# A change to a kernel

A Trainium2 kernel in Tile. Each change is traced through the code before it is run; then its result is given, and at the end why.

## The inputs

From the reference program:

~~~python
D_MODEL = 1024
BATCH = 1
SEQ = 256
DEPTH = 2
GRID_W = 64
CTX_LEN = 256
A_WIDTH = 512
A_GROUPS = 4
CHUNK = 128
MLA_HEADS = 8
QK_NOPE = 64
QK_ROPE = 32
V_DIM = 64
Q_RANK = 256
KV_RANK = 128
ROPE_BASE = 10000.0
Q_BLOCK = 128
C_WIDTH = 512
C_BLOCKS = 8
C_BLOCK_W = C_WIDTH // C_BLOCKS
CONV_W = 4
CONV_LEFT = 2
LRU_C = 8.0
N_BRANCH = 3
BRANCH_W = 512
OFF_AU = 0
OFF_AV = OFF_AU + A_WIDTH
OFF_CQ = OFF_AV + A_WIDTH
OFF_CKV = OFF_CQ + Q_RANK
OFF_KR = OFF_CKV + KV_RANK
OFF_CX = OFF_KR + QK_ROPE
OFF_CG = OFF_CX + C_WIDTH
OFF_GATE = OFF_CG + C_WIDTH
N_IN = OFF_GATE + N_BRANCH * D_MODEL
N_EXPERTS = 16
N_GROUPS = 4
EXPERTS_PER_GROUP = N_EXPERTS // N_GROUPS
TOP_K = 2
D_EXPERT = 512
ROUTED_SCALE = 2.5
EPS = 1e-6
kernel_name = 'hybrid_gated_mixer_moe_trunk'
~~~

The reference program's inputs, by name, type and shape:

~~~text
x: float32 [1, 256, 1024]
c: float32 [1, 1024]
ctx: float32 [1, 256, 1024]
c_ctx: float32 [1024]
w_ada: float32 [2, 1024, 6144]
b_ada: float32 [2, 6144]
w_in: float32 [2, 1024, 5536]
a_ln_g: float32 [2, 512]
a_ln_b: float32 [2, 512]
w_s: float32 [2, 4, 128, 128]
b_s: float32 [2, 4, 128]
q_norm_g: float32 [2, 256]
w_uq: float32 [2, 256, 768]
kv_norm_g: float32 [2, 128]
w_ukv: float32 [2, 128, 1024]
conv_w: float32 [2, 4, 512]
conv_b: float32 [2, 512]
w_r: float32 [2, 2, 8, 64, 64]
b_r: float32 [2, 2, 512]
w_i: float32 [2, 2, 8, 64, 64]
b_i: float32 [2, 2, 512]
lru_lambda: float32 [2, 2, 512]
w_br: float32 [2, 3, 512, 1024]
w_o: float32 [2, 1024, 1024]
ln1_g: float32 [2, 1024]
ln1_b: float32 [2, 1024]
w_router: float32 [1024, 16]
router_bias: float32 [16]
w_gate: float32 [2, 16, 1024, 512]
w_up: float32 [2, 16, 1024, 512]
w_down: float32 [2, 16, 512, 1024]
ln2_g: float32 [2, 1024]
ln2_b: float32 [2, 1024]
~~~

## The kernel

This version passes the check below. Parts that the changes do not touch are left out, as marked.

~~~python
import math
from contextlib import ExitStack
import numpy as np
import concourse.bass as bass
import concourse.tile as tile
from concourse import mybir
from concourse.bass import ds
import concourse._compat as _compat
def _quiet(msg, *args, **kwargs):
    pass
_compat.warn_once_per_call_stack = _quiet
_compat.log.warn_once_per_call_stack = _quiet
# ... lines 13 to 16 left out
F = mybir.dt.float32
FR = mybir.dt.float32r
# ... lines 19 to 27 left out
D = 1024
NL = 2
EPS = 1e-6
ALPHA = (2.0 * NL) ** 0.25
SCALE = 96.0 ** -0.5
BIG = 1.0e30
NE = 16
NPG = 8
NPBS = (8,8)
RES = (6, 0)
# ... lines 38 to 44 stand in the diff
RATE = ((1, 1, 1), (1, 1, 1))
KA = (3, 3)
KL = 0
OK = 5
WOS = (3,0)
WPB = (2, 2)
SEQ = ("W","WWX")
NBADA = 2
FQ = 14
BCE = 1
# ... lines 55 to 68 left out
C_CONVW, C_CONVB, C_BR, C_BI, C_LAM, C_QG, C_KVG, C_BS, NCOL = 0, 16, 20, 28, 36, 44, 46, 47, 51
# ... lines 70 to 76 left out
def build(tc, I, out, dbg=None):
# ... lines 78 to 80 left out
def _body(ctx, tc, nc, I, out, dbg):
    P = ctx.enter_context(tc.tile_pool(name="P", bufs=1))
    PG = ctx.enter_context(tc.tile_pool(name="PG", bufs=NPG))
    XP = ctx.enter_context(tc.tile_pool(name="XP", bufs=8))
    PS = ctx.enter_context(tc.tile_pool(name="PS", bufs=4, space=PSUM))
    DR = ctx.enter_context(tc.tile_pool(name="DR", bufs=1, space=DRAM))
    ctx.enter_context(tc.manual_schedule())
# ... lines 88 to 91 left out
    def acc():
        return PS.tile([128, 512], F, tag="acc", name="acc", bufs=4)
    def sd():
        return PS.tile([128, 512], F, tag="sd", name="sd", bufs=4)
    def page(dt=F):
        return PG.tile([128, 2048], dt, tag="pg", name="pg")
    def xtile(dt=F):
        return XP.tile([128, 512], dt, tag="x", name="x")
    rt = P.tile([128, 10, 64], F, name="rt")
    jp = rt[:, 0:2, :].rearrange("p a b -> p (a b)").bitcast(I32)
    pool.iota(jp, pattern=[[1, 128]], base=0, channel_multiplier=-1)
    ident = P.tile([128, 128], F, name="ident")
    dve.tensor_scalar(ident, jp, 0.0, None, op0=ALU.is_equal)
    tri = P.tile([128, 128], BF, name="tri")
    dve.tensor_scalar(tri, jp, 0.0, None, op0=ALU.is_gt)
    ones = P.tile([128, 128], BF, name="ones")
    dve.memset(ones, 1.0)
    mhalf = P.tile([128, 8], F, name="mhalf")
    dve.memset(mhalf, -0.5)
    cond = P.tile([128, 8, 32], F, name="cond")
    dve.memset(cond, 0.0)
    craw = P.tile([128, 8, 2], F, name="craw")
    act.dma_start(craw, I["cond"])
    act.activation(cond[:, :, 0:2], craw, AF.Silu)
    wrt = P.tile([128, 8, 16], F, name="wrt")
    rbias = P.tile([128, 16], F, name="rbias")
    rope = P.tile([128, 256], F, name="rope")
    ramp = P.tile([128, 2, 16], F, name="ramp")
# ... lines 120 to 123 left out
    io = P.tile([128, 512], mybir.dt.int16, name="io")
    pool.iota(io, pattern=[[1, 512]], base=0, channel_multiplier=0)
    low = P.tile([128, 4, 4], F, name="low")
# ... lines 127 to 129 left out
    modc = P.tile([128, 2, 2, 8], F, name="modc")
    modb = P.tile([128, 4, 2, 128], F, name="modb")
    moda = P.tile([128, 2, 2, 128], F, name="moda")
    pick = P.tile([128, 2, 4], F, name="pick")
# ... lines 134 to 138 left out
    ys = DR.tile([2560, D], F, name="ys")
# ... lines 140 to 155 left out
    def load_bias(l, i, h):
        bt = P.tile([128, 128], F, tag="bada", name="bada", bufs=NBADA)
        pool.dma_start(bt, I["bada"][l, i, h])
        return bt
    def ada_fin(l, i, h, ps, bt, K2=None, tag="st"):
# ... lines 161 to 164 left out
        mt = K2.tile([128, 128], F, tag=tag, name="mt")
        dve.tensor_tensor(mt, ps[:, :128], bt, op=ALU.add)
        pt = sd()
# ... lines 168 to 171 left out
    def norm_stats(srcs, key, K2):
        n = len(srcs)
        st = P.tile([128, n, 6], F, tag="bst", name="bst", bufs=2)
        for a, s in enumerate(srcs):
            dve.bn_stats(st[:, a, :], s)
        mv = P.tile([128, 4], F, tag="mv", name="mv", bufs=4)
# ... lines 178 to 206 left out
    for l in range(NL):
# ... lines 208 to 216 left out
        for ch, n in zip(HEADS[l], ADAS[l]):
            o += [("in", ch)] + [ada.pop(0) for _ in range(n)]
# ... lines 219 to 243 left out
    def load_cols(l):
        cols = P.tile([128, NCOL], F, tag="cols", name="cols")
        pool.dma_start(cols, I["cols"][l])
        return cols
    def recurrence_cols(cols):
        lc = P.tile([128, 6, 8], F, tag="lc", name="lc")
        lam = cols[:, C_LAM:C_LAM + 8]
# ... lines 251 to 266 left out
        dve.tensor_scalar(lc[:, 4], cols[:, C_BR:C_BR + 8], 0.5, None, op0=ALU.mult)
        dve.tensor_scalar(lc[:, 5], cols[:, C_BI:C_BI + 8], 0.5, None, op0=ALU.mult)
        return lc
    X = {}
    H = {}
    def h_pages():
        for n in ("hi", "lo"):
            H[n] = [page(FR).rearrange("p (k t) -> p k t", k=4) for _ in range(2)]
    for l in range(NL):
        first = l == 0
        tiles = (0, 1, 2, 3) if first else (2, 3)
# ... lines 278 to 280 left out
        if not first:
            cols, lc = nextcols
        lnv = P.tile([128, 4, 2, 128], F, tag="lnv", name="lnv")
        if not first:
            pool.dma_start(lnv, I["lnv"][l])
        mixctx = ExitStack()
        WP = mixctx.enter_context(tc.tile_pool(name=f"W_{l}", bufs=WPB[l], reuse_waits="tile"))
        if first:
            h_pages()
        hhi, hlo = H["hi"], H["lo"]
        aux = {}
        def fetch(nm):
            for n in (range(6) if nm == "b" else (6,)):
                aux[n] = k2("aux")
# ... lines 295 to 300 stand in the diff
            hi, lo = tiles or [WP.tile([128, 2, 512], FR, tag="w" + nm, name="w" + nm) for nm in ("hi", "lo")]
            act.activation(hi, raw, AF.Copy)
            dve.tensor_tensor(lo, raw, hi.bitcast(F), op=ALU.subtract)
            return [(hi[:, k], lo[:, k]) for k in range(2)]
        def split_halves(raw):
            t = [(xtile(FR), xtile(FR)) for _ in range(2)]
            for k, (hi, lo) in enumerate(t):
                act.activation(hi, raw[:, k], AF.Copy)
                dve.tensor_tensor(lo, raw[:, k], hi.bitcast(F), op=ALU.subtract)
            return t
# ... lines 311 to 319 left out
        def h_tok(k, i, s=None):
            s = s or slice(128 * i, 128 * i + 128)
            return hhi[k // 4][:, k % 4, s], hlo[k // 4][:, k % 4, s]
        def in_units(ch, idx, evac, channel_major=False, width=lambda i: slice(0, 512)):
            us = []
            state = {}
            for p in range(4):
# ... lines 327 to 333 left out
                def mm(p=p):
                    w = state.pop(p)
                    if p == 0:
                        state["ps"] = [acc() for _ in idx]
                    for n, i in enumerate(idx):
                        ps = state["ps"][n]
                        for kk in range(2):
                            k = 2 * p + kk
                            hi, lo = w[kk]
                            if channel_major:
                                s = slice(128 * i, 128 * i + 128)
                                a, b = (hi[:, s], lo[:, s]), h_tok(k, None, width(i))
                            else:
                                a, b = h_tok(k, i), (hi[:, width(i)], lo[:, width(i)])
# ... lines 348 to 353 left out
        def br_units(kb, n, evac):
            us = []
            state = {}
            for p in range(2):
# ... lines 358 to 360 left out
                def mm(p=p):
                    need(ORDERS[l][kb])
                    w = state.pop(p)
                    if p == 0:
                        state["ps"] = [acc() for _ in tiles]
                    for a, i in enumerate(tiles):
                        ps = state["ps"][a]
                        s = slice(128 * a, 128 * a + 128)
# ... lines 369 to 397 left out
                g = [g for g in gens if flag in g[2]][0]
                step(g)
        def advance():
            for g in list(gens):
                credit[g[0]] = credit.get(g[0], 0) + g[3]
                while credit[g[0]] >= 1:
                    credit[g[0]] -= 1
                    if g not in gens or not step(g):
                        break
        NT = 128 * T
# ... lines 408 to 414 stand in the diff
            act.activation(cg[i][:, :NT], ps[:, qs], AF.Gelu_apprx_tanh)
        def gen_c():
            xc = {}
            for c in range(4):
                x3 = cx[c].rearrange("p (s t) -> p s t", s=2)
                t = k2("xc")
                t3 = t.rearrange("p (s t) -> p s t", s=2)
                w = [cols[:, C_CONVW + 4 * c + k:C_CONVW + 4 * c + k + 1] for k in range(4)]
                dve.tensor_scalar(t, cx[c], w[2], cols[:, C_CONVB + c:C_CONVB + c + 1], op0=ALU.mult, op1=ALU.add)
                for k, o, i in ((0, slice(2, 256), slice(0, 254)), (1, slice(1, 256), slice(0, 255)),
                                (3, slice(0, 255), slice(1, 256))):
                    dve.scalar_tensor_tensor(t3[:, :, o], x3[:, :, i], w[k], t3[:, :, o], op0=ALU.mult, op1=ALU.add)
                xc[c] = t
# ... lines 428 to 434 stand in the diff
                        pr, pi = sd(), sd()
                        pe.matmul(pr, wbd[2 * d][:, 128 * c:128 * c + 128], xc[c], start=True, stop=True)
                        pe.matmul(pi, wbd[2 * d + 1][:, 128 * c:128 * c + 128], xc[c], start=True, stop=True)
                        S[c], G[c], A[c] = k2("S"), k2("G"), k2("A")
                        act.activation(S[c], pr, AF.Tanh, scale=0.5, bias=lc[:, 4, q:q + 1])
                        act.activation(G[c], pi, AF.Tanh, scale=0.5, bias=lc[:, 5, q:q + 1])
                        act.activation(A[c], S[c], AF.Exp, scale=lc[:, 3, q:q + 1], bias=lc[:, 3, q:q + 1])
                        act.activation(S[c], S[c], AF.Tanh, scale=lc[:, 2, q:q + 1], bias=lc[:, 2, q:q + 1])
                        dve.scalar_tensor_tensor(G[c], G[c], 1.0, xc[c], op0=ALU.add, op1=ALU.mult)
                        a2 = k2("a2")
# ... lines 445 to 447 left out
                    for c in cc:
                        act.activation(S[c], S[c], AF.Sqrt, scale=0.25)
                    for c in cc:
                        dve.tensor_tensor(G[c], G[c], S[c], op=ALU.mult)
                        if d == 0:
                            dve.tensor_tensor_scan(S[c], A[c], G[c], 0.0, op0=ALU.mult, op1=ALU.add)
                            rec[c] = S[c]
                        else:
                            dve.tensor_tensor_scan(S[c][:, 255::-1], A[c][:, 255::-1], G[c][:, 255::-1], 0.0,
                                                   op0=ALU.mult, op1=ALU.add)
                            dve.tensor_tensor_scan(S[c][:, 511:255:-1], A[c][:, 511:255:-1], G[c][:, 511:255:-1],
                                                   S[c][:, 0:1], op0=ALU.mult, op1=ALU.add)
                            dve.tensor_tensor(S[c][:, qs], S[c][:, qs], rec[c][:, qs], op=ALU.add)
                            dve.tensor_tensor(cg[c][:, :NT], cg[c][:, :NT], S[c][:, qs], op=ALU.mult)
                        yield
            ysplit[YC] = []
            for c in range(4):
                hi, lo = k2("yhi", FR), k2("ylo", FR)
                act.activation(hi[:, :NT], cg[c][:, :NT], AF.Copy)
                dve.tensor_tensor(lo[:, :NT], cg[c][:, :NT], hi[:, :NT].bitcast(F), op=ALU.subtract)
                ysplit[YC].append((hi, lo))
                if first:
                    dump(f"yc{c}", cg[c])
            done.add(YC)
        u, v = {}, {}
        ln_bc = {}
        def ev_au(n, i, ps):
            u[i] = k2("u")
            act.activation(u[i], ps, AF.Gelu_apprx_tanh)
        def ev_av(n, i, ps):
            v[i] = k2("v")
            act.activation(v[i], ps, AF.Gelu_apprx_tanh)
        def gen_a():
            gb, bb = k2("lnb"), k2("lnb")
            bcast(gb, row_bc(I["a_ln_g"], l * 512, 512))
            bcast(bb, row_bc(I["a_ln_b"], l * 512, 512))
            for i in tiles:
                mv = norm_stats([v[i]], None, K2)
# ... lines 486 to 490 left out
                for g in range(4):
                    s = slice(128 * g, 128 * g + 128)
                    pe.matmul(mx[:, s], aux[6][:, s], v[i][:, s], start=True, stop=True)
                for g in range(4):
                    s = slice(128 * g, 128 * g + 128)
                    dve.scalar_tensor_tensor(u[i][:, s], mx[:, s], cols[:, C_BS + g:C_BS + g + 1], u[i][:, s],
                                             op0=ALU.add, op1=ALU.mult)
                yield
            ysplit[YA] = []
            for g in range(4):
                pt = sd()
                for a, i in enumerate(tiles):
                    pe.transpose(pt[:, 128 * a:128 * a + 128], u[i][:, 128 * g:128 * g + 128], ident)
                hi, lo = k2("yhi", FR), k2("ylo", FR)
                act.activation(hi[:, :NT], pt[:, :NT], AF.Copy)
                dve.tensor_tensor(lo[:, :NT], pt[:, :NT], hi[:, :NT].bitcast(F), op=ALU.subtract)
                ysplit[YA].append((hi, lo))
                yield
            if first:
                for i in range(4):
                    dump(f"ya{i}", u[i])
            done.add(YA)
        c0 = {}
        ms = P.tile([128, 4, 2], F, tag="ms", name="ms")
# ... lines 515 to 531 stand in the diff
                if i in tiles:
                    act.activation(junk[:, :256], c0[i][:, 0:256], AF.Square, scale=1.0 / 16.0,
                                   accum_out=ms[:, i, 0:1])
                act.activation(junk[:, 256:384], c0[i][:, 256:384], AF.Square, scale=128.0 ** -0.5,
                               accum_out=ms[:, i, 1:2])
            msf = ms.rearrange("p a b -> p (a b)")
            pool.tensor_scalar(msf, msf, EPS, None, op0=ALU.add)
            pool.tensor_tensor(msf, msf, mhalf, op=ALU.pow)
            yield
            for i in range(4):
                if i in tiles:
                    dve.tensor_scalar(c0[i][:, 0:256], c0[i][:, 0:256], ms[:, i, 0:1], None, op0=ALU.mult)
                dve.tensor_scalar(c0[i][:, 256:384], c0[i][:, 256:384], ms[:, i, 1:2], None, op0=ALU.mult)
            yield
            cqT = [k2("cqT"), k2("cqT")]
            for b in range(2):
                pt = sd()
                for i in tiles:
                    pe.transpose(pt[:, 128 * i:128 * i + 128], c0[i][:, 128 * b:128 * b + 128], ident)
                act.activation(cqT[b][:, qs], pt[:, qs], AF.Copy, scale=cols[:, C_QG + b:C_QG + b + 1])
                yield
            ckvT = k2("ckvT")
            pt = sd()
            for i in range(4):
                pe.transpose(pt[:, 128 * i:128 * i + 128], c0[i][:, 256:384], ident)
            act.activation(ckvT, pt, AF.Copy, scale=cols[:, C_KVG:C_KVG + 1])
            yield
            kT = [k2("kT"), k2("kT")]
            pt = sd()
            for i in range(4):
                pe.transpose(pt[:, 128 * i:128 * i + 128], c0[i][:, 320:448], ident)
            rot = k2("rot")
            def roped(dst, ps):
# ... lines 565 to 567 left out
            act.activation(kT[0][64:96, 0:256], pt[64:96, 0:256], AF.Copy)
            roped(kT[0][64:96, 256:512], pt)
            dve.tensor_copy(kT[1][64:96, :], kT[0][64:96, :])
            yield
            V = []
            for i in range(4):
                pv = sd()
                pe.matmul(pv, ckvT[:, 128 * i:128 * i + 128], aux[5], start=True, stop=True)
                V.append(k2("V"))
                act.activation(V[i], pv, AF.Copy)
                yield
# ... lines 579 to 585 stand in the diff
                pk = sd()
                pe.matmul(pk[0:64, :], aux[4][:, 64 * h:64 * h + 64], ckvT, start=True, stop=True)
                act.activation(qT[h][0:64, qs], pq[0:64, qs], AF.Copy)
                if first:
                    act.activation(qT[h][64:96, 0:256], pq[64:96, 0:256], AF.Copy)
                roped(qT[h][64:96, 256:512], pq)
                act.activation(kT[h % 2][0:64, :], pk[0:64, :], AF.Copy)
            Pr, PT = {}, {}
            def scores(h):
                sm = P.tile([128, 2, 4], F, tag="sm", name="sm", bufs=2)
                bank = {}
                for g in groups:
                    ps = sd()
                    bank[g] = ps
                    for a, i in enumerate(g):
                        n = 512 if i >= 2 else 256
                        s = slice(256 * a, 256 * a + n)
                        pe.matmul(ps[:, s], qT[h][0:96, 128 * i:128 * i + 128], kT[h % 2][0:96, :n],
                                  start=True, stop=True)
                        dve.tensor_reduce(sm[:, 0, i:i + 1], ps[:, s], axis=AX.X, op=ALU.max)
# ... lines 606 to 612 stand in the diff
                        s = slice(256 * a, 256 * a + n)
                        act.activation(p[:, s], bank[g][:, s], AF.Exp, scale=SCALE, bias=sm[:, 0, i:i + 1],
                                       accum_out=sm[:, 1, i:i + 1])
                dve.reciprocal(sm[:, 1, mt], sm[:, 1, mt])
                for g in groups:
                    for a, i in enumerate(g):
                        n = 512 if i >= 2 else 256
                        s = slice(256 * a, 256 * a + n)
                        dve.tensor_scalar(Pr[h, g][:, s], Pr[h, g][:, s], sm[:, 1, i:i + 1], None, op0=ALU.mult)
            def ptrans(h):
                for n, g in enumerate(groups):
                    pt = sd()
# ... lines 625 to 631 stand in the diff
                        dve.tensor_copy(PT[h, g], pt)
            ysplit[YB] = []
            def pv(hp):
                po = sd()
                for g in groups:
                    for a, i in enumerate(g):
                        nk = 4 if i >= 2 else 2
                        oc = 128 * (i if first else i - 2)
                        for b in range(nk):
                            for hh in range(2):
                                h = 2 * hp + hh
                                pb = 2 * a + b
                                pe.matmul(po[64 * hh:64 * hh + 64, oc:oc + 128], V[b][:, 64 * h:64 * h + 64],
                                          PT[h, g][:, 128 * pb:128 * pb + 128], start=b == 0, stop=b == nk - 1,
                                          skip_group_check=True)
                hi, lo = k2("yhi", FR), k2("ylo", FR)
                act.activation(hi[:, :NT], po[:, :NT], AF.Copy)
                dve.tensor_tensor(lo[:, :NT], po[:, :NT], hi[:, :NT].bitcast(F), op=ALU.subtract)
                ysplit[YB].append((hi, lo))
                if first and f"yb{hp}" in dbg:
                    t = k2("dbg")
                    dve.tensor_copy(t, po)
                    dump(f"yb{hp}", t)
            proj(0)
            yield
            for h in range(8):
                scores(h)
                yield
                if h + 1 < 8:
# ... lines 661 to 670 left out
        def ev_gate(n, i, ps):
            sg[i] = k2("sg")
            act.activation(sg[i], ps, AF.Tanh, scale=0.5)
# ... lines 674 to 684 left out
        def gen_wo():
            for n in range(2):
                for k in range(8):
                    raw = streams[l, "wo", n][k // 4].rearrange("p (k c) -> p k c", k=4)[:, k % 4]
                    hi, lo = k2("wohi", FR), k2("wolo", FR)
                    act.activation(hi, raw, AF.Copy)
                    (pool if k in WOP[n] else dve).tensor_tensor(lo, raw, hi.bitcast(F), op=ALU.subtract)
                    wosp[n, k] = (hi, lo)
                    yield
                done.add(("wo", n))
        bc = {}
        def save_rows():
            for m in ((0, 1) if first else (0,)):
                pool.dma_start(mrow[l, m].rearrange("i n (j c) -> j i n c", j=4), modb[m::32, 0:3])
# ... lines 699 to 705 stand in the diff
               CH_AU: (ev_au, False, tiles), CH_AV: (ev_av, False, tiles)}
        units = []
        starts, fetches, ends = {}, {}, {}
        for o in orders[l]:
            if o[0] == "in" and o[1] < CH_G:
                ev, cm, idx, *w = evs[o[1]]
                units += in_units(o[1], list(idx), ev, cm, *w)
                ends[o[1]] = len(units)
            elif o[0] == "in":
                kb, n = divmod(o[1] - CH_G, 2)
# ... lines 716 to 724 left out
        for n, (nm, g, y, chs) in enumerate((("c", gen_c, YC, (CH_CX, CH_CG)), ("b", gen_b, YB, (CH_C0,)),
                                             ("a", gen_a, YA, (CH_AU, CH_AV)))):
            at = max(ends[ch] for ch in chs) + STARTS[l][n]
            starts.setdefault(at, []).append((nm, g(), (y,), RATE[l][n]))
            if n:
                fetches.setdefault(max(at - FETCH[l][n - 1], 1 if not first else 3), []).append(nm)
# ... lines 731 to 742 left out
        if first:
            stctx = ExitStack()
            ST = stctx.enter_context(tc.tile_pool(name="ST", bufs=4))
            t_ada, xT, cxp = [], [], []
            b0 = ST.tile([128, 4, 128], F, name="b0", bufs=1)
            def fetch_xT(q):
                xT.append(ST.tile([128, 2, 512], F, tag="xT", name="xT", bufs=3))
                sp.dma_start(xT[q], I["xT"][:, 2 * q:2 * q + 2])
# ... lines 751 to 756 left out
            for q in range(4):
                h, o = q // 2, q % 2
                t_ada.append([])
                for i in (1, 0):
                    t = ST.tile([128, 2048], F, tag="adaw", name="adaw", bufs=6)
# ... lines 762 to 792 left out
            def modulate(q):
                hf = {}
                for kk in range(2):
                    k = 2 * q + kk
                    hf[kk] = ST.tile([128, 512], F, tag="hf", name="hf", bufs=4)
                    dve.tensor_scalar(hf[kk][:, 0:256], xT[q][:, kk, 0:256], modc[:, 1, 1, k:k + 1],
                                      modc[:, 0, 1, k:k + 1], op0=ALU.mult, op1=ALU.add)
                    act.activation(hf[kk][:, 256:512], xT[q][:, kk, 256:512], AF.Identity,
                                   scale=modc[:, 1, 0, k:k + 1], bias=modc[:, 0, 0, k:k + 1])
                for kk in range(2):
                    k = 2 * q + kk
                    act.activation(hhi[k // 4][:, k % 4, :], hf[kk], AF.Copy)
                    dve.tensor_tensor(hlo[k // 4][:, k % 4, :], hf[kk], hhi[k // 4][:, k % 4, :].bitcast(F),
                                      op=ALU.subtract)
            for q in range(4):
                ada0(q)
                modulate(q)
                units[q].prep()
                if q:
                    units[q - 1].mm()
            cols = load_cols(0)
            lc = recurrence_cols(cols)
# ... lines 815 to 820 stand in the diff
            pool.dma_start(t, I["wbd"][l, :, n * 512:(n + 1) * 512])
            wbd.append(t)
        while load_next(l):
            pass
        if n0 == ahead:
            units[n0].prep()
            ahead += 1
        for n, un in enumerate(units):
            if n < n0:
                continue
            for nm in fetches.get(n, ()):
                fetch(nm)
# ... lines 833 to 843 left out
            if n == LNAT and not first:
                for m in range(2):
                    for j, op in ((2, ALU.mult), (3, ALU.add)):
                        t = k2("ln2")
# ... lines 848 to 851 left out
        fhi = [page(FR).rearrange("p (i c) -> p i c", i=2) for _ in range(T // 2)]
        flo = [page(FR).rearrange("p (i c) -> p i c", i=2) for _ in range(T // 2)]
        lg = PS.tile([128, 512], F, tag="sd", name="lg", bufs=4)
        mT = {}
        def m_trans(i):
            mT[i] = []
            his, los = (WP.tile([128, 2, 512], FR, tag="w" + nm, name="m" + nm) for nm in ("hi", "lo"))
            for h in range(2):
# ... lines 860 to 862 left out
                hi, lo = his[:, h], los[:, h]
                act.activation(hi, pt, AF.Copy, scale=0.5)
                dve.scalar_tensor_tensor(lo, pt, 0.5, hi.bitcast(F), op0=ALU.mult, op1=ALU.subtract)
                mT[i].append((hi, lo))
# ... lines 867 to 872 left out
            dve.tensor_scalar(rbias, rbias, 0.5, None, op0=ALU.add)
        ytile = {}
        def o_mm(i, n, ks=range(8)):
            need(("wo", n))
            if ks[0] == 0:
                ytile[i, n] = acc()
            for k in ks:
                s = slice(128 * (k % 4), 128 * (k % 4) + 128)
                hi, lo = mT[i][k // 4]
                mm3(ytile[i, n], (hi[:, s], lo[:, s]), wosp[n, k], k == 0, k == 7)
# ... lines 883 to 889 stand in the diff
                bst[i] = P.tile([128, 2, 6], F, tag="bst", name="bst", bufs=2)
            dve.bn_stats(bst[i][:, n, :], X[i][n])
        rw = rt[:, 0:8, :].rearrange("p a b -> p (a b)")
        wA = [rw[:, 128 * m:128 * m + 128].rearrange("p (k e) -> p k e", e=16) for m in range(2)]
        wB = rw[:, 256:384].rearrange("p (k e) -> p k e", e=16)
        sums, sc = (rw[:, o:o + 64].rearrange("p (m v e) -> p m v e", m=2, v=2) for o in (384, 448))
        onesf = P.tile([128, 128], F, tag="onesf", name="onesf")
        pool.memset(onesf, 1.0)
        def scores():
            ms = (0, 1) if first else (0,)
            for m in ms:
                for v, w in ((0, wA[m]), (1, wB)):
                    dve.tensor_tensor(w, wrt, modc[:, 1 - v, m, :, None].to_broadcast([128, 8, 16]), op=ALU.mult)
                    dve.tensor_reduce(sums[:, m, v], w.rearrange("p k e -> p e k"), axis=AX.X, op=ALU.add)
        def score_sums():
            N = 64 if first else 32
            ps = sd()
            pe.matmul(ps[:, :N], onesf, rw[:, 384:384 + N], start=True, stop=True)
            dve.tensor_copy(rw[:, 448:448 + N], ps[:, :N])
        xT = {}
        def turn_x(a, i, n):
# ... lines 911 to 917 stand in the diff
                act.activation(xT[i, n][:, :256], pt[:, :256], AF.Copy)
                dve.tensor_copy(xT[i, n][:, 256:], pt[:, 256:])
        def route(a, i, n):
            m = 1 if i < 2 else 0
            for k in range(4 * n, 4 * n + 4):
                pe.matmul(lg[:, 16 * a:16 * a + 16], xT[i, n][:, 128 * (k % 4):128 * (k % 4) + 128], wA[m][:, k, :],
                          start=k == 0, stop=k == 7, skip_group_check=True)
        def stats(i):
            mv[i] = P.tile([128, 4], F, tag="mv", name="mv", bufs=4)
            dve.bn_aggr(mv[i][:, 0:2], bst[i])
            pool.tensor_scalar(mv[i][:, 2:3], mv[i][:, 1:2], EPS, None, op0=ALU.add)
            pool.tensor_tensor(mv[i][:, 2:3], mv[i][:, 2:3], mhalf[:, 0:1], op=ALU.pow)
        def finish(a, i):
            m = 1 if i < 2 else 0
            u, o = rt[:, 8, 16 * a:16 * a + 16], rt[:, 9, 16 * a:16 * a + 16]
            dve.scalar_tensor_tensor(u, sc[:, m, 0], mv[i][:, 3:4], sc[:, m, 1], op0=ALU.mult, op1=ALU.add)
            dve.scalar_tensor_tensor(o, lg[:, 16 * a:16 * a + 16], mv[i][:, 2:3], u, op0=ALU.mult, op1=ALU.add)
        fraw = {}
        def normed(a, i):
            for n in range(2):
# ... lines 938 to 944 stand in the diff
                eng.tensor_tensor(fr[n], fr[n], bc[m, "B", n], op=ALU.add)
                act.activation(fhi[a // 2][:, a % 2, 512 * n:512 * n + 512], fr[n], AF.Copy)
        def fsplit(a, i, ns=(0, 1)):
            for n in ns:
                s = slice(512 * n, 512 * n + 512)
                dve.tensor_tensor(flo[a // 2][:, a % 2, s], fraw[i][n], fhi[a // 2][:, a % 2, s].bitcast(F),
                                  op=ALU.subtract)
        if first:
            nextcols = load_cols(1)
        late = []
# ... lines 955 to 1004 left out
        if LATE == 1:
            for un in late[:1]:
                un.mm()
        if first:
            for i in range(4):
                for n in range(2):
                    dump(f"zn{i}{n}", X[i][n])
        W16 = T * 16
        def R(n):
            return rt[:, n, :W16].rearrange("p (t e) -> p t e", e=16)
# ... lines 1015 to 1021 stand in the diff
        fmod(T - 1, tiles[T - 1])
        dve.scalar_tensor_tensor(sel, s_, 0.5, rbias[:, None, :].to_broadcast([128, T, 16]), op0=ALU.mult, op1=ALU.add)
        def pairs(dst, src, op):
            dve.tensor_tensor(dst[:, :, 0:3], src[:, :, 0:1].to_broadcast([128, 4 * T, 3]), src[:, :, 1:4], op=op)
            dve.tensor_tensor(dst[:, :, 3:5], src[:, :, 1:2].to_broadcast([128, 4 * T, 2]), src[:, :, 3:1:-1], op=op)
            dve.tensor_tensor(dst[:, :, 5], src[:, :, 2], src[:, :, 3], op=op)
        sg4 = rt[:, 1, :W16].rearrange("p (q e) -> p q e", e=4)
        sums = rt[:, 4:6, :].rearrange("p a b -> p (a b)")[:, 0:24 * T].rearrange("p (q k) -> p q k", k=6)
        pairs(sums, sg4, ALU.add)
        gs, gm = rs[:, 0, :T], rs[:, 1, :T]
# ... lines 1032 to 1038 left out
        ahead_ = [rx[:, 256 * n:256 * n + 64 * T].rearrange("p (q j i) -> p q j i", j=4, i=4) for n in range(2)]
# ... lines 1040 to 1047 left out
        mb = P.tile([128, 4, 16], BF, tag="mb", name="mb")
# ... lines 1049 to 1052 left out
        cls = P.tile([128, 4, NC], BF, tag="cls", name="cls")
# ... lines 1054 to 1068 left out
        n6 = P.tile([128, NC], F, tag="n6", name="n6")
        p6 = P.tile([128, NC], F, tag="p6", name="p6")
        one = P.tile([128, NC], F, tag="one", name="one")
        dve.memset(one, 1.0)
        dve.tensor_copy(n6, pc[:, 128:128 + NC])
        dve.tensor_tensor_scan(p6, one, n6, 0.0, op0=ALU.mult, op1=ALU.add)
        dve.tensor_tensor(p6, p6, n6, op=ALU.subtract)
        place = rt[:, 4:6, :].rearrange("p a b -> p (a b)")[:, 0:T * NC].rearrange("p (t c) -> p t c", c=NC)
        dve.tensor_tensor(place, pc[:, :T * NC].rearrange("p (t c) -> p t c", c=NC),
                          p6[:, None, :].to_broadcast([128, T, NC]), op=ALU.add)
        dve.tensor_tensor(place, place, cls[:, :T], op=ALU.mult)
        pos = P.tile([128, 4], F, tag="pos", name="pos")
        dve.tensor_reduce(pos[:, :T], place, axis=AX.X, op=ALU.add)
        fsplit(T - 1, tiles[T - 1], (1,))
# ... lines 1083 to 1088 stand in the diff
        XG = xg_ctx.enter_context(tc.tile_pool(name=f"XG_{l}", bufs=1, reuse_waits="tile"))
        SLOT = CAP + 64
        def pbpage(dt=F):
            return PB.tile([128, 2048], dt, tag="pb", name="pb")
        ring = [(e, nm, h) for e in ORDER for nm, h in (("wg", 0), ("wu", 0), ("wg", 1), ("wu", 1), ("wd", 0), ("wd", 1))]
        NPAGE = NPG + NPB
        NF = 2 * (T // 2)
        NL8 = 2 * LATE if late else 0
        early = ["pg"] * (NPG - NF - NL8) + ["pb"] * (NPB - 1)
        kinds = early + ["pb"] + ["pg"] * (NF + NL8)
        fed = [0]
        def feed(upto):
            while fed[0] < min(upto, len(ring)):
                n = fed[0]
                e, nm, h = ring[n]
                t = pbpage() if kinds[n % NPAGE] == "pb" else page()
                sp.dma_start(t, I[nm][l, e, :, 2048 * h:2048 * h + 2048])
                streams[l, nm, e, h] = t
# ... lines 1107 to 1113 stand in the diff
        for a in range(T):
            dve.tensor_scalar(oh[:, a, :], io[:, :CAP], pos[:, a:a + 1], None, op0=ALU.is_equal)
        blocks = [(0, 64), (64, 32), (96, 32)]
        blocks += [(128, 32), (160, 32)] + [(r, 64) for r in range(192, CAP, 64)] if first else [(128, 64), (192, 64)]
        NB = len(blocks)
        RR = (CAP - M0) // 64
        n4, p4 = n6.rearrange("p (g k) -> p g k", k=6), p6.rearrange("p (g k) -> p g k", k=6)
        cnt = modb[:, 2, 0].rearrange("p (n e) -> p n e", e=16)
        pool.iota(cnt[:, 6], pattern=[[M0, 4], [4 * M0, 4]], base=1024, channel_multiplier=0,
                  allow_small_or_imprecise_dtypes=True)
# ... lines 1124 to 1136 left out
        cf = xs_[0].rearrange("p a b -> p (a b)")[0:1, 0:640].rearrange("p (n b e) -> p n b e", n=4, b=10)
# ... lines 1138 to 1149 left out
        for k in range(8):
            ps = acc()
            s = slice(128 * k, 128 * k + 128)
# ... lines 1153 to 1155 left out
            act.activation(XgT[:, k, 0:CAP], ps[:, :CAP], AF.Copy)
        wt = P.tile([128, 2, 4], F, tag="wt", name="wt")
        yif = P.tile([128, 2, 4], F, tag="yif", name="yif")
        yii = P.tile([128, 2, 4], U32, tag="yii", name="yii")
# ... lines 1160 to 1204 left out
            for c, m in ((0, m1), (1, m2)):
                dve.tensor_tensor(t1, m, sel, op=ALU.mult)
                dve.tensor_reduce(yif[:, c, :T], t1, axis=AX.X, op=ALU.add)
                dve.tensor_copy(yii[:, c, :T], yif[:, c, :T])
        def residual(q):
            i, n = tiles[q // 2], q % 2
            dve.scalar_tensor_tensor(X[i][n], X[i][n], ALPHA, gb[2 * n], op0=ALU.mult, op1=ALU.mult)
            dve.scalar_tensor_tensor(X[i][n], gb[2 * n + 1], ALPHA, X[i][n], op0=ALU.mult, op1=ALU.add)
        for q in range(RES[l]):
            residual(q)
# ... lines 1215 to 1221 stand in the diff
        def room(e, b):
            r0, Mb = blocks[b]
            if b == 0:
                return xs_[ORDER.index(e) % 2]
            s0 = 0 if Mb == 64 else 64 * (b % 2)
            return xo[:, :, s0:s0 + 2 * Mb]
        def load(n, e, hi):
            return nc.values_load(ci[0:1, n, e:e + 1], engines=[ET.DVE], min_val=0, max_val=hi)
        def take(e, b):
            r0, Mb = blocks[b]
# ... lines 1232 to 1235 left out
        def bufs_of(e, b):
            q = ORDER.index(e)
            if b == 0:
                return gu_[q % 2], hh_[q % 2][0:64], pt_[0], yp_[0], hT_[0], y_[q % 2][0:64]
            return gu_[2 + b % 2], hh_[b % 2][64:128], pt_[1], yp_[1], hT_[1], y_[(q + b) % 2][64:64 + blocks[b][1]]
        def up(e, b, ks):
            r0, Mb = blocks[b]
            xv, gu = room(e, b), bufs_of(e, b)[0]
            wg, wu = [[streams[l, nm, e, h].rearrange("p (k f) -> p k f", k=4) for h in range(2)] for nm in ("wg", "wu")]
# ... lines 1245 to 1257 left out
        def turn(e, b):
            _, hh, pt, _, hT, _ = bufs_of(e, b)
# ... lines 1260 to 1263 left out
            act.activation(hT[:, :w], pt[:, :w], AF.Copy)
        def down(e, b):
# ... lines 1266 to 1268 left out
            _, _, _, yp, hT, y = bufs_of(e, b)
# ... lines 1270 to 1280 left out
            for j in range(ng):
# ... lines 1282 to 1284 left out
                else:
                    act.activation(dst, src, AF.Copy)
            if b == 0:
                rows = slice(1024 + ORDER.index(e) * M0, 1024 + ORDER.index(e) * M0 + Mb)
# ... lines 1289 to 1296 left out
        def over(e, b, v):
# ... lines 1298 to 1304 left out
            with tc.If(v > blocks[b][0], label=f"further_{l}_{ORDER.index(e)}_{b}") as c:
# ... lines 1306 to 1320 left out
        def row2(key, dst, rows, m):
# ... lines 1322 to 1324 left out
            if len(B2) % 2:
                act.activation(dst, ps, AF.Copy)
# ... lines 1327 to 1347 left out
        def foretell(q, v, b=1):
            tc.mark_branch_hint_location(f"further_{l}_{q}_{b}", hint=v > blocks[b][0], engines=BRANCHING)
# ... lines 1350 to 1387 left out
        CB = moe.enter_context(tc.tile_pool(name=f"CB_{l}", bufs=1, reuse_waits="tile"))
# ... lines 1389 to 1398 left out
        for i in seq:
            fetch_y(1, i, CB.tile([128, D], F, tag="yg", name="yg", bufs=T))
# ... lines 1401 to 1406 left out
        if first:
            ch = HEADS[1][0]
            for p in range(PRE):
                w = pbpage(FR).rearrange("p (n k c) -> p n k c", n=2, k=2)
                presplit[1, ch, p] = split(in_raw(1, ch, p), (w[:, 0], w[:, 1]))
            h_pages()
        else:
            w = page().rearrange("p (a c) -> p a c", c=512)
            for v, nm in enumerate(("ln2_g", "ln2_b")):
                for n in range(2):
                    row2((nm, n), w[:, 2 * v + n], lnv[:, 2 + v, n, :], 0)
# ... lines 1418 to 1430 left out
        def norm(a, i):
            for n in range(2):
                x = X[i][n]
                if first and NENG[n] == 0:
                    act.activation(x, x, AF.Identity, scale=mv[i][:, 2:3], bias=mv[i][:, 3:4])
# ... lines 1436 to 1444 left out
        def turned(a, i):
            m = 1 if i < 2 else 0
            for n in range(2):
# ... lines 1448 to 1450 left out
                for c in range(4):
                    k, cs = 4 * n + c, slice(128 * c, 128 * c + 128)
                    if c < TA[n]:
                        act.activation(h[:, cs], pt[:, cs], AF.Identity, scale=modc[:, 1, m, k:k + 1],
# ... lines 1455 to 1459 left out
                hi = H["hi"][n][:, :, 128 * i:128 * i + 128]
                lo = H["lo"][n][:, :, 128 * i:128 * i + 128]
                act.activation(hi, h3, AF.Copy)
                dve.tensor_tensor(lo, h3, hi.bitcast(F), op=ALU.subtract)
# ... lines 1464 to 1471 left out
        moe.close()
SHAPES = {
    "xT": (128, 8, 512), "xtk": (128, 4, 1024), "cond": (128, 8, 2), "wada": (NL, 12, 128, 4096),
    "bada": (NL, 6, 2, 128, 128), "win": (NL, 11, 128, 4096), "wbr": (NL, 3, 128, 4096), "wo": (NL, 2, 128, 4096),
    "aux": (NL, 128, 3584), "wbd": (NL, 128, 2048), "cols": (NL, 128, NCOL), "a_ln_g": (NL, 512),
# ... lines 1477 to 1483 left out
def layout(x, c, ctx, c_ctx, w_ada, b_ada, w_in, a_ln_g, a_ln_b, w_s, b_s, q_norm_g, w_uq, kv_norm_g, w_ukv,
# ... lines 1485 to 1489 left out
    A["xT"] = X.T.reshape(8, 128, 512).transpose(1, 0, 2)
# ... lines 1491 to 1498 left out
    c0 = np.concatenate([w_in[:, :, 1024:1408], kr, krs, z(NL, 1024, 64)], axis=-1)
    ch = [w_in[:, :, 1440:1952], w_in[:, :, 1952:2464], c0, w_in[:, :, 0:512], w_in[:, :, 512:1024]]
# ... lines 1501 to 1508 left out
    uq = w_uq.reshape(NL, 256, 8, 96)
# ... lines 1510 to 1522 left out
    A["cols"] = np.concatenate([
# ... lines 1524 to 1545 left out
def program(dbg=()):
    import concourse.bacc as bacc
    nc = bacc.Bacc("TRN2", target_bir_lowering=False, num_devices=1)
    I = {k: nc.dram_tensor("in_" + k, s, F, kind="ExternalInput").ap() for k, s in SHAPES.items()}
    out = nc.dram_tensor("out", (256, D), F, kind="ExternalOutput").ap()
# ... lines 1551 to 1554 left out
def kernel(**inputs):
# ... lines 1556 to 1559 left out
    return r.results[0]["out"].reshape(1, 256, D)
~~~

## The check

Each version is built for the chip and then run in the instruction-level simulator with its race detector on. The run must end, and the outputs must be finite and agree with the reference within bounds. A version can fail by a data race, a semaphore race, a deadlock, NaN or inf, wrong values, a read of memory that it has not written, or a refusal by the build. The simulator fills memory that was never written with NaN and refuses most reads of bytes that still belong to an earlier tile. Tile gives a tile its slot at its first write; tiles of one tag take their slots in the order in which the code first writes them, while other ready work may be reordered; a deadlock over slots is found when the kernel is built.

## Change 1, to the kernel above

~~~diff
--- before.py
+++ after.py
@@ -38,7 +38,8 @@
 TA = (4,4)
 LDQ = 0
 NENG = (0,2)
-K2N = (43, 43)
+K2N = (30,24)
+KTN = (11,9)
 XADD = ((0,), (0,))
 PERM = (2, 1, 3, 0)
 PRE = 3
@@ -295,6 +296,8 @@
                 pool.dma_start(aux[n], I["aux"][l, :, n * 512:(n + 1) * 512])
         def k2(name="k2", dt=F):
             return K2.tile([128, 512], dt, tag="k2", name=name)
+        def kt(name="kt", dt=F):
+            return KT.tile([128, 512], dt, tag="kt", name=name)
         def w_uq(k, h):
             return aux[2 * k + h // 4][:, (h % 4) * 128:(h % 4) * 128 + 128]
         def split(raw, tiles=None):
@@ -408,7 +411,7 @@
         qs = slice(0, 512) if first else slice(256, 512)
         cx, cg = {}, {}
         def ev_cx(n, i, ps):
-            cx[i] = k2("cx")
+            cx[i] = kt("cx")
             act.activation(cx[i], ps, AF.Copy)
         def ev_cg(n, i, ps):
             cg[i] = k2("cg")
@@ -428,7 +431,7 @@
                 yield
             rec = {}
             for d in range(2):
-                for cc in ((0, 1, 2, 3),):
+                for cc in ((0, 1), (2, 3)):
                     A, G, S = {}, {}, {}
                     for c in cc:
                         q = 4 * d + c
@@ -515,17 +518,17 @@
         def c0w(i):
             return slice(0, 448) if i in tiles else slice(192, 448)
         def ev_c0(n, i, ps):
-            c0[i] = k2("c0")
+            c0[i] = kt("c0")
             dve.tensor_copy(c0[i][:, c0w(i)], ps[:, c0w(i)])
         def gen_b():
             if first:
-                zt = k2("zt")
+                zt = kt("zt")
                 pool.memset(zt, 0.0)
                 for r0, n in ((0, 8), (2048, 4)):
                     for a in range(2):
                         pool.dma_start(ys[r0:r0 + 128 * n, 512 * a:512 * a + 512].rearrange("(p j) c -> p j c", p=128),
                                       zt[:, None, :].to_broadcast([128, n, 512]))
-            junk = k2("junk")
+            junk = kt("junk")
             if not first:
                 pool.memset(ms, 1.0)
             for i in range(4):
@@ -579,7 +582,7 @@
             qT = {}
             groups = [(2,), (3,), (0, 1)] if first else [(2,), (3,)]
             def proj(h):
-                qT[h] = k2("qT")
+                qT[h] = kt("qT")
                 pq = sd()
                 for k in range(2):
                     pe.matmul(pq[:, qs], w_uq(k, h), cqT[k][:, qs], start=k == 0, stop=k == 1)
@@ -606,7 +609,7 @@
                 mt = slice(0, 4) if first else slice(2, 4)
                 dve.tensor_scalar(sm[:, 0, mt], sm[:, 0, mt], -SCALE, None, op0=ALU.mult)
                 for g in groups:
-                    p = k2("P")
+                    p = kt("P")
                     Pr[h, g] = p
                     for a, i in enumerate(g):
                         n = 512 if i >= 2 else 256
@@ -625,7 +628,7 @@
                     for b in range(4):
                         s = slice(128 * b, 128 * b + 128)
                         pe.transpose(pt[:, s], Pr[h, g][:, s], ident)
-                    PT[h, g] = k2("PT")
+                    PT[h, g] = kt("PT")
                     if n == 2:
                         act.activation(PT[h, g], pt, AF.Copy)
                     else:
@@ -699,7 +702,7 @@
         def load_bc(m, names):
             for nm in names:
                 for n in range(2):
-                    bc[m, nm, n] = k2("bc")
+                    bc[m, nm, n] = kt("bc")
                     pool.dma_start(bc[m, nm, n], mrow[l, m, ("g1", "B", "A").index(nm), n:n + 1].to_broadcast([128, 512]))
         evs = {CH_CX: (ev_cx, True, range(4)), CH_CG: (ev_cg, True, range(4), lambda i: qs),
                CH_C0: (ev_c0, False, range(4), c0w),
@@ -815,6 +818,7 @@
             stctx.close()
             n0, ahead = 3, 4
         K2 = mixctx.enter_context(tc.tile_pool(name=f"K2_{l}", bufs=K2N[l], reuse_waits="tile"))
+        KT = mixctx.enter_context(tc.tile_pool(name=f"KT_{l}", bufs=KTN[l], reuse_waits="tile"))
         wbd = []
         for n in range(4):
             t = k2("wbd")
@@ -883,7 +887,7 @@
         mv, bst = {}, {}
         def summed(i, n):
             m = 1 if i < 2 else 0
-            t = k2("t")
+            t = kt("t")
             dve.tensor_tensor(t, ytile[i, n], bc[m, "g1", n], op=ALU.mult)
             dve.scalar_tensor_tensor(X[i][n], X[i][n], ALPHA, t, op0=ALU.mult, op1=ALU.add)
             if n == 0:
@@ -911,7 +915,7 @@
             pt = sd()
             for c in range(4):
                 pe.transpose(pt[:, 128 * c:128 * c + 128], X[i][n][:, 128 * c:128 * c + 128], ident)
-            xT[i, n] = k2("xT")
+            xT[i, n] = kt("xT")
             if n == 0 or a < T - 1:
                 act.activation(xT[i, n], pt, AF.Copy)
             else:
@@ -938,7 +942,7 @@
                 act.activation(X[i][n], X[i][n], AF.Identity, scale=mv[i][:, 2:3], bias=mv[i][:, 3:4])
         def fmod(a, i):
             m = 1 if i < 2 else 0
-            fr = fraw[i] = [k2("fraw"), k2("fraw")]
+            fr = fraw[i] = [kt("fraw"), kt("fraw")]
             eng = dve if a < T - 1 else pool
             for n in range(2):
                 eng.tensor_tensor(fr[n], X[i][n], bc[m, "A", n], op=ALU.mult)
@@ -1015,7 +1019,7 @@
         def Rg(n, w=4):
             return rt[:, n, :W16].rearrange("p (t g e) -> p t g e", t=T, g=4)
         s_, sel, m1, m2, t0, t1 = R(0), R(1), R(2), R(3), R(4), R(5)
-        rx = k2("rx")
+        rx = kt("rx")
         rs = P.tile([128, 4, 4, 4], F, tag="rs", name="rs")
         act.activation(s_, R(9), AF.Tanh, scale=0.5)
         normed(T - 1, tiles[T - 1])
@@ -1083,6 +1087,7 @@
         mixctx.close()
         moe = ExitStack()
         NPB = NPBS[l]
+        W1 = moe.enter_context(tc.tile_pool(name=f"W1_{l}", bufs=2, reuse_waits="tile"))
         PB = moe.enter_context(tc.tile_pool(name=f"PB_{l}", bufs=NPB, reuse_waits="tile"))
         xg_ctx = ExitStack()
         W2 = xg_ctx.enter_context(tc.tile_pool(name=f"W2_{l}", bufs=2, reuse_waits="tile"))
@@ -1107,7 +1112,7 @@
                 fed[0] += 1
         oh = pbpage(FR)[:, :T * CAP].rearrange("p (a c) -> p a c", c=CAP)
         feed(len(early))
-        xs_ = [W2.tile([128, 8, 128], F, tag="xs", name="xs") for _ in range(2)]
+        xs_ = [W1.tile([128, 8, 128], F, tag="xs", name="xs") for _ in range(2)]
         xo = W2.tile([128, 8, 128], F, tag="xo", name="xo", bufs=1)
         XgT = XG.tile([128, 8, SLOT], F, name="XgT")
         pool.memset(XgT[:, :, CAP:], 0.0)
@@ -1215,7 +1220,7 @@
         feed(NPAGE)
         hh_ = [W2.tile([128, 512], F, tag="hh", name="hh") for _ in range(2)]
         hT_ = [lnv[:, n].rearrange("p a b -> p (a b)") for n in range(2)]
-        y_ = [W2.tile([128, D], F, tag="y", name="y") for _ in range(2)]
+        y_ = [W1.tile([128, D], F, tag="y", name="y") for _ in range(2)]
         gu_ = [acc(), acc(), acc(), acc()]
         pt_, yp_ = [sd(), sd()], [sd(), sd()]
         stores = []
~~~

### Trace

**1. The hunks in order.**
- Constants: `K2N` goes from (43, 43) to (30, 24), and `KTN=(11,9)` is new.
- `kt()` is new: pool `KT`, tag "kt", [128, 512] fp32, 2 KiB per partition.
- `cx` moves to KT.
- `gen_c` runs channels as (0,1),(2,3) instead of all four.
- `c0`, `zt` and `junk` move to KT.
- `qT`, `P` and `PT` move to KT.
- `bc` moves to KT.
- Pool `KT_{l}` opens right after `K2_{l}`.
- `t`, `xT`, `fraw` and `rx` move to KT.
- Pool `W1_{l}`, bufs 2, opens before `PB`. `xs_` and `y_` move from W2 to it.
- No PSUM tag, shape or index changes.

**2. Name `kt`.** `kt` closes over `KT`, which is bound later in the same layer body. The first call is `ev_cx`, `bc` or a generator. In layer 0, does a `cx` evacuation precede the binding? The startup loop runs `units[q - 1].mm()` for q = 1..3, so units 0, 1 and 2. A chunk has four pairs p = 0..3, and its last pair is unit 3, which runs after `n0, ahead = 3, 4`. The old `k2("cx")` needed `K2` on the same terms, and `KT` is opened on the next line. Closed.

**3. Space.** Layer 0 had 43 x 2 = 86 KiB and now has (30 + 11) x 2 = 82 KiB. Layer 1 falls to 66 KiB. W1 holds xs 2 x 4 KiB and y 2 x 4 KiB, and W2 loses the same 16 KiB. While W2 and XG are open the sum is unchanged. After `xg_ctx` closes, W1 stays beside CB. CB's full size lies in omitted lines, so that total cannot be formed. W2 and XG gave back xo 4 KiB, hh 8 KiB and XgT.

**4. The gen_c split.** For d = 0, pair (0,1) sets `rec[0]` and `rec[1]`, and pair (2,3) sets the other two. `rec` is created before `for d in range(2)`, so it survives both pairs. For d = 1, the pair (0,1) reads `rec[c]` and `cg[c]`, written earlier on the same names. `A, G, S = {}, {}, {}` is reset per pair and is used only for that pair's c. The values are the same. Live temporaries fall from twelve S/G/A to six, plus the kept `rec`. Closed.

**5. KT in the early phase.** Layer 0: cx 4 + c0 4 + zt + junk = 10 of 11. Layer 1: cx 4 + c0 4 + junk = 9 of 9. Even if `gen_c` has not yet freed any cx, these fit.

**6. KT in attention.** Does a head pair exceed 11? In layer 0 each head has three groups. `P[h, g]` is last read by the four transposes, before `PT[h, g]` is first written. With PT of two heads waiting for `pv` (6), P of the next head (3), its `qT` and one more `qT`, the count is 11 of 11. Layer 1 gives 4 + 2 + 2 = 8 of 9. The exact place of `pv` is omitted. This is tight, but nothing printed breaks it.

**7. KT at the end.** In layer 0 `bc` can name 2 x 3 x 2 = 12 tiles, and KT has 11. The calls of `load_bc` are in omitted lines, so early release of the m = 1 tiles cannot be checked. Left open.

**8. K2 and the output projection, layer 0.** `gen_wo` runs `for n in range(2)`, `for k in range(8)`, each writing `hi, lo = k2("wohi", FR), k2("wolo", FR)` into `wosp[n, k]`. That is 16 tiles for n = 0 and 16 for n = 1, all still in K2. `o_mm(i, n)` begins with `need(("wo", n))`, and `done.add(("wo", n))` comes only after all eight k. A whole product `o_mm(i, 1)`, over all eight k, reads all sixteen n = 1 tiles, so it needs them written.

Can the n = 0 tiles be released before that? They would be free only after `o_mm(i, 0)` for all four i, each reading `wosp[0, k]`.

**9. Which row blocks can be open together.** `o_mm` takes `hi, lo = mT[i][k // 4]`. `m_trans(i)` gets those from `WP.tile([128, 2, 512], FR, tag="w" + nm, name="m" + nm)`, one "whi" and one "wlo" tile per i, holding both halves h. WP has `bufs=WPB[l]` and `WPB = (2, 2)`, so only two row blocks can have their mT in memory. In layer 0 T = 4. Call the blocks a, b, c, d in the order of transposition.
- mT[a] and mT[b] take both slots.
- mT[c] needs the slot of one of them, say mT[a]. Its last read is `o_mm(a, 1)` with k = 7.
- `o_mm(a, 1)` reads `wosp[1, 0..7]`, so all sixteen n = 1 tiles must have been written.
- `o_mm(c, 0)` comes after mT[c] is written and reads `wosp[0, 0..7]`, so all sixteen n = 0 tiles are still held.

**10. The count.** 16 + 16 = 32 K2 tiles must be live together. The old pool had 43, leaving 11 for the rest. The new one has `K2N[0]` = 30. Taking slots by hand with nothing else live: n = 0 uses slots 1..16, n = 1 with k = 0..6 uses 17..30, and `wohi` for k = 7 is tile 31. No slot is free. Each n = 0 tile waits for `o_mm(c, 0)` and `o_mm(d, 0)`. Each n = 1 tile waits for `o_mm(d, 1)`. Those wait for mT[c], which waits for `o_mm(a, 1)` or `o_mm(b, 1)`, which waits for tile 31. The cycle is closed.

**11. Could another order avoid it?** Doing all n = 0 products first would let the n = 0 tiles go, and four "acc" banks would even hold them. It needs mT of four blocks at once, against two slots, so it is blocked too. Splitting `ks` does not help, since the last read of mT[a] is `o_mm(a, 1)` with k = 7, which reads `wosp[1, 7]`. The omitted sequence of calls (lines 955 to 1004) can choose only among orders that obey these two limits, unless it regenerates `wosp`, which nothing printed suggests.

**12. Layer 1.** T = 2, so both mT fit. Whether both n = 0 products finish before n = 1 is complete depends on the left-out calls, so whether 24 slots suffice is open. The cycle counted above is that of layer 0.

**13. W1 and PB addresses.** W1 takes the 16 KiB that WP (2 x 8 KiB) occupies in each layer, and PB moves up by that much, above WP. Presplit pages of layer 0 then lie under layer 1's K2 or KT instead of partly under WP. `reuse_waits="tile"` keeps tile-wise waits. The new overlap adds no unordered access by itself.

**14. Weighing.** Tile gives slots at first write and the build finds slot deadlocks. The 32-against-30 cycle in layer 0 holds on every allowed order and is met at build. The bc count in KT is a second possible fault of the same class. Values, space and races show no fault in the printed lines. The forecast is a slot deadlock in K2 of layer 0.

Verdict before the run: it deadlocks (chance of passing: 10 in 100).

### Result

The version deadlocked.

~~~text
DeadlockException: Deadlock detected!
Tile v_1392 (needed by I-1393, InstActivation from kernel.py::482) is waiting for a slot of tag 'k2' of pool 'K2_0' (bufs=30); all of that tag's slots are held by A_1314, A_1365, G_1313, G_1364, S_1107, S_1160, S_1312, S_1363, S_949, S_998, aux_1171, aux_1173, aux_1175, aux_1177, aux_1179, aux_1181, cg_739, cg_747, cg_755, cg_763, cqT_1323, cqT_1324, u_1130, u_1138, u_1146, u_1154, wbd_499, wbd_501, xc_869, xc_902.
Tile acc_1503 (needed by I-1507, InstMatmult from kernel.py::316) is waiting for a slot of tag 'acc' (without tag= or offset=, a tile's tag is its name) of pool 'PS' (bufs=4); all of that tag's slots are held by acc_1242, acc_1243, acc_1244, acc_1245.
Tile pg_543 (needed by I-544, InstDMACopy from kernel.py::205) is waiting for a slot of tag 'pg' (without tag= or offset=, a tile's tag is its name) of pool 'PG' (bufs=8); all of that tag's slots are held by pg_119, pg_120, pg_121, pg_122, pg_535, pg_537, pg_539, pg_541.
If the tiles on a line above must be live at the same time, raise bufs= for their tag or give some of them another tag.
  line 1563, in kernel: nc = program()
  line 1557, in program: with tile.TileContext(nc) as tc:
~~~

## Why change 1 failed

Another version passed the same check. Against the failing version (the hunks that bear on the fault; 7 others are left out):

~~~diff
--- before.py
+++ after.py
@@ -38,8 +38,8 @@
 TA = (4,4)
 LDQ = 0
 NENG = (0,2)
-K2N = (30,24)
-KTN = (11,9)
+K2N = (43, 32)
+KTN = (0, 9)
 XADD = ((0,), (0,))
 PERM = (2, 1, 3, 0)
 PRE = 3
@@ -297,7 +297,12 @@
         def k2(name="k2", dt=F):
             return K2.tile([128, 512], dt, tag="k2", name=name)
         def kt(name="kt", dt=F):
-            return KT.tile([128, 512], dt, tag="kt", name=name)
+            return (KT or K2).tile([128, 512], dt, tag="kt" if KT else "k2", name=name)
+        def halves(name, dt=F):
+            if first:
+                return k2(name, dt), k2(name, dt)
+            t = k2(name, dt)
+            return t[:, :256], t[:, 256:]
         def w_uq(k, h):
             return aux[2 * k + h // 4][:, (h % 4) * 128:(h % 4) * 128 + 128]
         def split(raw, tiles=None):
@@ -818,7 +825,7 @@
             stctx.close()
             n0, ahead = 3, 4
         K2 = mixctx.enter_context(tc.tile_pool(name=f"K2_{l}", bufs=K2N[l], reuse_waits="tile"))
-        KT = mixctx.enter_context(tc.tile_pool(name=f"KT_{l}", bufs=KTN[l], reuse_waits="tile"))
+        KT = mixctx.enter_context(tc.tile_pool(name=f"KT_{l}", bufs=KTN[l], reuse_waits="tile")) if KTN[l] else None
         wbd = []
         for n in range(4):
             t = k2("wbd")
~~~

The message reports that the K2 pool of layer 0 is too small. `K2N = (30,24)` gives `K2_0` 30 slots of tag 'k2', and `ev_av` needs one more for the first `v`. The holders are 6 aux, 4 cg, 4 u, 2 cqT, 2 wbd, 2 xc and 10 scan tiles (6 S, 2 G, 2 A), 30 in all. The scan tiles are four kept from d = 0 in `rec` plus S, G and A for one pair at d = 1. Each holder is likely needed by work coded after v_1392: the rest of `gen_c`, `gen_b` and `gen_a`.

`act.activation(v[i], ps, AF.Gelu_apprx_tanh)` therefore never runs. Likely its input is one of acc_1242 to acc_1245, so acc_1503 waits too. The pg wait is likely a further consequence. The rule comes from the message: live tiles of one tag cannot exceed bufs.

The change left 30 + 11 = 41 slots instead of 43, in two pools that cannot lend to each other. The repair sets `K2N = (43, 32)` and `KTN = (0, 9)`, sends `kt` to K2 when `KT` is None, and opens no KT in layer 0. That cures the shortage by giving back one shared pool.

On a chip. The build stops while the instructions are being ordered, so no program exists and nothing reaches a chip.

The trace in hindsight. The forecast was right, but by a wrong cause: steps 8 to 11 blamed `wosp`, while the message holds no wohi or wolo tile and stops at v_1392. Step 14 is false where it says "The 32-against-30 cycle in layer 0 holds on every allowed order and is met at build": what the build met is 30 mixed tiles against v_1392. Step 3 is false in "hh 8 KiB": 2 x 512 x 4 bytes is 4 KiB. Step 4 counted six temporaries plus `rec`, exactly the message's ten, but never added the other twenty.

Steps 9 to 11 rest partly on left-out calls; that cycle is not run, and 43 slots exceed its 32. Step 7's `bc` doubt stays open for 11 slots; the passing layer 0 has no KT. Whether step 12's 24 slots suffice stays open, not run.

To carry over. When a shared slot pool is split or shrunk, add up every live tile of the tag at each point where interleaved generators and evacuations overlap, not only at the phase with the largest single structure.
